# A change to a kernel

A Trainium2 kernel in raw Bass. Each change is traced through the code before it is run; then its result is given, and at the end why.

## The inputs

From the reference program:

~~~python
D_MODEL = 1024
BATCH = 1
SEQ = 2048
DEPTH = 2
GRID_W = 64
CTX_LEN = 256
HEAD_DIM = 64
ROPE_BASE = 10000.0
LN_EPS = 1e-5
A_HEADS = D_MODEL // 256
A_KV_HEADS = A_HEADS // 2
A_GROUP = A_HEADS // A_KV_HEADS
A_WIDTH = A_HEADS * HEAD_DIM
A_KV_WIDTH = A_KV_HEADS * HEAD_DIM
WINDOW = 128
B_HEADS = 3 * D_MODEL // 512
B_QK_DIM = 32
B_V_DIM = 2 * B_QK_DIM
B_QK_WIDTH = B_HEADS * 2 * B_QK_DIM
B_WIDTH = B_HEADS * B_V_DIM
Q_BLOCK = 128
C_HEADS = 3 * D_MODEL // 512
C_WIDTH = C_HEADS * HEAD_DIM
C_GATE_WIDTH = 2 * 2 * C_HEADS
CHUNK = 64
D_MIX = A_WIDTH + B_WIDTH + C_WIDTH
D_IN = 2 * A_WIDTH + 2 * A_KV_WIDTH + 2 * B_QK_WIDTH + 2 * B_WIDTH + 5 * C_WIDTH + C_GATE_WIDTH
ALPHA = (2 * DEPTH) ** 0.25
BETA = (8 * DEPTH) ** -0.25
kernel_name = "hymba_style_diffusion_hybrid_block"
_drawn_inputs = setup_inputs
def setup_inputs(seed: int = 0) -> dict:
    key = jax.random.key(seed)
    ks = jax.random.split(key, 16)
    def nrm(k, shape, s):
        return jax.random.normal(k, shape, jnp.float32) * s
    return {
        "x": nrm(ks[0], (BATCH, SEQ, D_MODEL), 1.0),
        "c": nrm(ks[1], (BATCH, D_MODEL), 1.0),
        "ctx": nrm(ks[2], (BATCH, CTX_LEN, D_MODEL), 1.0),
        "c_ctx": nrm(ks[3], (D_MODEL,), 1.0),
        "w_mod": nrm(ks[4], (DEPTH, D_MODEL, 3 * D_MODEL), 0.5 * D_MODEL ** -0.5),
        "b_mod": nrm(ks[5], (DEPTH, 3 * D_MODEL), 0.02),
        "w_in": nrm(ks[6], (DEPTH, D_MODEL, D_IN), D_MODEL ** -0.5),
        "attn_sink": nrm(ks[7], (DEPTH, A_HEADS), 0.5),
        "diff_lambda": nrm(ks[8], (DEPTH, 4, B_QK_DIM), 0.1),
        "diff_norm_g": 1.0 + nrm(ks[9], (DEPTH, B_V_DIM), 0.02),
        "mlstm_i_bias": nrm(ks[10], (DEPTH, 2, C_HEADS), 0.1),
        "mlstm_f_bias": jnp.linspace(3.0, 6.0, C_HEADS, dtype=jnp.float32) + nrm(ks[11], (DEPTH, 2, C_HEADS), 0.1),
        "mlstm_norm_g": 1.0 + nrm(ks[12], (DEPTH, C_WIDTH), 0.02),
        "w_out": nrm(ks[13], (DEPTH, D_MIX, D_MODEL), BETA * D_MIX ** -0.5),
        "ln_g": 1.0 + nrm(ks[14], (DEPTH, D_MODEL), 0.02),
        "ln_b": nrm(ks[15], (DEPTH, D_MODEL), 0.02),
    }
def setup_inputs(seed=0):
    import zlib
    import numpy as np
    out = dict(_drawn_inputs(seed))
    spreads = {}
    factors = {'ctx': 8.0,
     'c_ctx': 5.493,
     'b_mod': 8.0,
     'attn_sink': 64.0,
     'diff_lambda': 8.0,
     'diff_norm_g': 49.661,
     'mlstm_i_bias': 64.0,
     'mlstm_f_bias': 2.951,
     'mlstm_norm_g': 64.0}
    for name, (base, spread) in spreads.items():
        noise = np.random.default_rng([zlib.crc32(name.encode()), seed]).standard_normal(out[name].shape)
        drawn = base * np.exp(spread * noise) if base else spread * noise
        out[name] = jnp.asarray(drawn.astype(out[name].dtype))
    for name, factor in factors.items():
        out[name] = (out[name] * factor).astype(out[name].dtype)
    return out
~~~

## The kernel

This version passes the check below. Parts that the changes do not touch are left out, as marked.

~~~python
from contextlib import ExitStack
import numpy as np
import concourse.bass as bass
from concourse import mybir
F32 = mybir.dt.float32
BF16 = mybir.dt.bfloat16
ALU = mybir.AluOpType
ACT = mybir.ActivationFunctionType
AX = mybir.AxisListType
P = 128
DM = 1024
KT = DM // P
DEPTH = 2
SEQ, CTX = 2048, 256
TOK = SEQ + CTX
NT = TOK // P
NTL = SEQ // P
HD = 64
A_HEADS, A_KV = 4, 2
B_HEADS, B_QK = 6, 32
# ... lines 21 to 27 left out
VA, SA, VB, SB, VM, SC, NW = 0, 128, 384, 768, 1152, 1536, 1920
TILES = 16
PADTOK = TOK + 2 * WIN
LAT0, CTX0 = WIN, SEQ + 2 * WIN
TB = [(512 * b, 512) for b in range(4)] + [(SEQ, CTX)]
class Chain:
    def __init__(self, eng, sem):
        self.eng, self.sem, self.base, self.n = eng, sem, 0, 0
    def turn(self, base):
        self.base, self.n = base, 0
# ... lines 38 to 42 left out
    def __init__(self, nc, stack, io, d):
        self.nc, self.stack, self.io, self.d = nc, stack, io, d
        self.stage = 0
# ... lines 46 to 60 left out
    nc, io, d, ps = k.nc, k.io, k.d, k.ps
    with ExitStack() as st:
        sb = k.buffers(st)
# ... lines 64 to 67 left out
        w_ld, b_ld, done, added, stored, cols_ld = names["w_ld"], names["b_ld"], names["done"], names["added"], names["stored"], names["cols_ld"]
        block = st.enter_context(nc.Block())
# ... lines 70 to 104 left out
    nc, io, d, ps = k.nc, k.io, k.d, k.ps
    with ExitStack() as st:
        sb = k.buffers(st)
        wn = sb("wn", [P, NCH, KT, CW])
        xt = sb("xt", [P, 2, DM])
        hs = sb("hs", [P, 2, KT, P])
        nt = sb("nt", [P, 2, NW])
        sz = sb("sz", [P, 2, CW])
        block = st.enter_context(nc.Block())
        w_ld, x_ld, n_st = s["w_ld"], s["x_ld"], s["n_st"]
        turned, h_ready, kept = s["turned"], s["h_ready"], s["kept"]
# ... lines 116 to 125 left out
            def store(i, u):
                sp.wait_ge(n_ready, 2 * i + (u + 1))
                sp.dma_start(d["nat"][bass.ds(i * (2 * P) + u * P, P), :], nt[:, u, :]).then_inc(n_st[u], 16)
# ... lines 129 to 144 left out
            def turn(i, u, t):
                for j in range(KT):
                    tr = nc.tensor.transpose(ps[:, j // 4, (j % 4) * P:(j % 4 + 1) * P],
                                             xt[:, u, j * P:(j + 1) * P], k.ident[:])
                tr.then_inc(turned, 1)
# ... lines 150 to 247 left out
def transposed_project(k, l, hT, s, kinds, first, pairs, out):
    nc, io, d, ps = k.nc, k.io, k.d, k.ps
# ... lines 250 to 252 left out
    NB = len(TB)
    R = sum(rope) * 4
    with ExitStack() as st:
        sb = k.buffers(st)
# ... lines 257 to 263 left out
        block = st.enter_context(nc.Block())
        w_ld, tab_ld, o_st, prod, evac, rot, rot_free, done, chain = (
            s["w_ld"], s["tab_ld"], s["o_st"], s["prod"], s["evac"], s["rot"], s["rot_free"], s["done"], s["chain"])
        which = 1 if split else 0
        blocks = [(u, b) for u in range(2) for b in range(NB)]
# ... lines 269 to 276 left out
            def store(i, n, u, b):
                sp.wait_ge(done, 2 * NB * i + (n + 3))
                t0, w = TB[b]
                for dst, src in out(i, u, b, t0, w, ob[:, n % 2, :, 0:w]):
                    sp.dma_start(dst, src).then_inc(o_st[n % 2], 16)
            def turn(i, more):
                for n, (u, b) in enumerate(blocks):
                    store(i, n, u, b)
                    if b == NB - 1 and more:
                        sp.wait_ge(prod, 2 * NB * i + NB * (u + 1))
                        sp.dma_start(wt[:, u, :, :], io["w_tr"][l, bass.ds(2 * i + (first + 2 + u), 1), :, :, :]
                                     .rearrange("o p k n -> p (o k) n")).then_inc(w_ld[u], 16)
# ... lines 289 to 325 left out
            def body(i):
                for n, (u, b) in enumerate(blocks):
                    w = TB[b][1]
                    act.wait_ge(prod, 2 * NB * i + (n + 1))
                    act.wait_ge(done, 2 * NB * i + (n + 1))
                    nc.scalar.copy(qs[:, n % 2, 0:w], ps[:, b, 0:w]).then_inc(evac, 1)
# ... lines 332 to 374 left out
SV = HD + 1
PV = 2 * SV
# ... lines 377 to 379 left out
    nc, io, d, ps = k.nc, k.io, k.d, k.ps
    with ExitStack() as st:
        sb = k.buffers(st)
        gi, gf, keep, tmp, logf, b, m = (sb(n, [64, TOK]) for n in ("gi", "gf", "keep", "tmp", "logf", "b", "m"))
        stat = sb("stat", [64, 4, TOK])
        turn = sb("turn", [64, 2, 4, P])
# ... lines 386 to 388 left out
        block = st.enter_context(nc.Block())
        cleared, g_ld, v_ld, k_ld, dve_s, act_s, row_st = (
            s[n] for n in ("cleared", "g_ld", "v_ld", "k_ld", "gate_steps", "gate_exps", "row_st"))
        staged, turned, kept = s["staged"], s["turned"], s["kept"]
# ... lines 393 to 498 left out
    nc, io, d, ps = k.nc, k.io, k.d, k.ps
    with ExitStack() as st:
        sb = k.buffers(st)
        kw = sb("kw", [P, 2, 2, C_HEADS, HD])
        dec = sb("dec", [P, 2, PAIRS_C, NT])
        block = st.enter_context(nc.Block())
        d_ld, weighed, prod, stepped = s["d_ld"], s["weighed"], s["prod"], s["stepped"]
        head = [(NT - 2, NT - 1, NT - 1, NT - 2), (NT - 1, NT - 2, 0, NTL - 1)]
# ... lines 507 to 522 left out
            def body(n, u, f, b, fn, bn):
                pool.wait_ge(prod, n + 1)
                for way, c in ((0, f), (1, b)):
                    op = nc.gpsimd.tensor_tensor(
                        kw[:, u, way, :, :], knat[:, bass.ds(c, 1), :].rearrange("p o (h e) -> p (o h) e", e=HD),
                        cols[:, bass.ds(c, 1), UPDATE, way * C_HEADS:(way + 1) * C_HEADS].rearrange("p o h -> p (o h)")
                        .unsqueeze(2).to_broadcast([P, C_HEADS, HD]), ALU.mult)
                op.then_inc(weighed, 1)
# ... lines 531 to 567 left out
    nc, io, d, ps = k.nc, k.io, k.d, k.ps
    with ExitStack() as st:
        sb = k.buffers(st)
# ... lines 571 to 579 left out
        both = sb("both", [P, 2, UNITS, HD])
        yt = sb("yt", [P, 2, C_HEADS * HD])
        block = st.enter_context(nc.Block())
        (m_ld, c_ld, y_st, cleared, logits, gated, scored, mixed, intra, inter, inter_free, chain, ready, y_done) = (
            s[n] for n in ("m_ld", "c_ld", "y_st", "cleared2", "logits", "gated", "scored", "mixed", "intra", "inter",
                           "inter_free", "den_steps", "ready", "y_done"))
# ... lines 586 to 599 left out
            def store(c, u):
                sp.wait_ge(y_done, c + (1 + 2))
                sp.dma_start(d["y"][bass.ds(c * P, P), 640:DM], yt[:, u, :]).then_inc(y_st[u], 16)
# ... lines 603 to 624 left out
            def score(c, u, turn):
                pe.wait_ge(c_ld[u], 16 * LOADS * turn + 16 * LOADS)
                for p in range(PAIRS_C):
                    mm = nc.tensor.matmul(ps[:, p // 2, (p % 2) * 256:(p % 2) * 256 + 256], kt[:, u, p, :],
                                          qd[:, u, p, :, :].rearrange("p h t -> p (h t)"), start=True, stop=True)
                mm.then_inc(scored, 1)
# ... lines 631 to 647 left out
            def body(c, u, i, more):
                if more:
                    score(c + 1, 1 - u, i + u)
                    pe.wait_ge(inter_free, 2 * c + 2)
                    incoming(c + 1, 1 - u)
                    within(c + 1, 1 - u)
# ... lines 654 to 710 left out
            def body(c, u, i, more):
                if more:
                    logit(c + 1, 1 - u, i + u)
                finish(c, u)
                if more:
                    mix(c + 1, 1 - u)
# ... lines 717 to 729 left out
        sb = k.buffers(st)
# ... lines 731 to 737 left out
def window(k, l, s):
    nc, io, d, ps = k.nc, k.io, k.d, k.ps
    SCALE = HD ** -0.5
    NK = CTX + 3 * WIN
    with ExitStack() as st:
        sb = k.buffers(st)
# ... lines 744 to 751 left out
        pr = sb("pr", [P, A_HEADS, NK])
        pt = sb("pt", [P, 2, 5, 2 * P])
        mx, nm, sums, es, rs = (sb(n, [P, 2, A_HEADS]) for n in ("mx", "nm", "sums", "es", "rs"))
        ot = sb("ot", [P, 2 * P])
        yt = sb("yt", [P, 2, A_HEADS * HD])
        block = st.enter_context(nc.Block())
        c_ld, ld, y_st, cleared, scored, maxed, chain, weighed, turned, ev_a, ev_d, summed, o_out, back, y_done = (
            s[n] for n in ("c_ld", "ld", "y_st", "cleared", "scored", "maxed", "chain", "weighed", "turned", "ev_a",
                           "ev_d", "summed", "o_out", "back", "y_done"))
        banks = lambda nk: {t: (4 + t // 2, (t % 2) * 256) for t in range(5)} if nk == 5 else {0: (4, 0), 1: (5, 0)}
# ... lines 762 to 787 left out
            def store(n, u):
                sp.wait_ge(y_done, n + 1)
                sp.dma_start(d["y"][bass.ds(n * P, P), 0:A_HEADS * HD], yt[:, u, :]).then_inc(y_st[u], 16)
# ... lines 791 to 793 left out
            def turn(i, local):
                for u in range(2):
                    sp.wait_ge(summed, 4 * i + (2 * u + 4))
                    load(2 * i + (u + 2), u, local)
                    store(2 * i + u, u)
# ... lines 799 to 844 left out
            def turn_back(n):
                pe.wait_ge(o_out, n + 2)
                for h in range(2):
                    tr = nc.tensor.transpose(ps[:, 6, 256 + h * P:256 + (h + 1) * P], ot[:, h * P:(h + 1) * P], k.ident[:])
                tr.then_inc(back, 1)
# ... lines 850 to 867 left out
        def _(act):
            act.sem_inc(ev_a, 1)
            act.sem_inc(weighed, 2)
            def weigh(n, u, h, nk):
# ... lines 872 to 875 left out
                nc.scalar.activation(pr[:, h, 0:width], ps[:, 2 * (h % 2):2 * (h % 2) + 2, :].rearrange("p b t -> p (b t)")[:, 0:width],
                                     ACT.Exp, bias=nm[:, u, h:h + 1], scale=SCALE,
                                     accum_out=sums[:, u, h:h + 1]).then_inc(weighed, 1)
            def move(n, g, nk):
# ... lines 880 to 896 left out
        def _(dve):
# ... lines 898 to 906 left out
            def most(n, u, h, nk):
                dve.wait_ge(scored, 4 * n + (h + 1))
                width = NK if nk == 5 else CTX
                link(nc.vector.reduce_max(mx[:, u, h:h + 1], ps[:, 2 * (h % 2):2 * (h % 2) + 2, :].rearrange("p b t -> p (b t)")[:, 0:width], AX.X))
                nc.vector.tensor_scalar(nm[:, u, h:h + 1], mx[:, u, h:h + 1], -SCALE, nsink[:, h:h + 1],
                                        ALU.mult, ALU.min).then_inc(maxed, 1)
            def move(n, g, nk):
                dve.wait_ge(turned, 2 * n + (g + 3))
                dve.wait_ge(summed, 2 * n + (g + 1))
                if nk == 5:
                    nc.vector.tensor_copy(pt[:, g, 2:4, :].rearrange("p t q -> p (t q)"), ps[:, 5, :]).then_inc(ev_d, 1)
                else:
                    nc.vector.tensor_copy(pt[:, g, 1, :], ps[:, 5, 0:256]).then_inc(ev_d, 1)
            def take_sums(n):
                dve.wait_ge(summed, 2 * n + 4)
                dve.wait_ge(back, n) if not isinstance(n, int) or n > 0 else None
                nc.vector.tensor_copy(ot[:], ps[:, 7, 0:2 * P]).then_inc(o_out, 1)
            def finish(n, u, turn_of):
                dve.wait_ge(weighed, 4 * n + 6)
                link(nc.vector.tensor_tensor(rs[:, u, :], sums[:, u, :], es[:, u, :], ALU.add))
                link(nc.vector.reciprocal(rs[:, u, :], rs[:, u, :]))
                dve.wait_ge(back, n + 1)
                dve.wait_ge(y_st[u], turn_of)
                nc.vector.tensor_tensor(
# ... lines 931 to 933 left out
                    ALU.mult).then_inc(y_done, 1)
            def body(n, u, i, nk, mask, before):
# ... lines 936 to 938 left out
                if before:
                    move(n - 1, 1, 2 if (nk == 2 and u == 1) else 5)
                    take_sums(n - 1)
                most(n, u, 2, nk)
                most(n, u, 3, nk)
                if before:
                    finish(n - 1, 1 - u, 16 * i + 16 * u)
                move(n, 0, nk)
            def last(n, nk):
                link.turn(6 * n - 2)
                move(n - 1, 1, nk)
# ... lines 950 to 960 stand in the diff
    kk = lambda part: d["qkb"][1, part, rows, k_span]
    for dst, part, order in ((dst_q, q, ((0, 0, 1, 1), (0, 1, 2, 2))), (dst_k, kk, ((0, 1, 0, 1), (2, 2, 0, 1)))):
        for a in range(2):
            for n in range(4):
                sp.dma_start(dst(m, a)[B_QK * n:B_QK * n + B_QK], part(order[a][n])).then_inc(sem, 16)
STACK_LOADS = 32
def lambdas(k, l, s, nlam):
    nc, io = k.nc, k.io
    with ExitStack() as st:
        sb = k.buffers(st)
        lv, pv, e, li = sb("lv", [P, 4, B_QK]), sb("pv", [P, 2, B_QK]), sb("e", [P, 2]), sb("li", [P, 1])
        ld, steps, exps = s["lam_ld"], s["lam_steps"], s["lam_exps"]
        block = st.enter_context(nc.Block())
# ... lines 974 to 987 left out
        @block.scalar
        def _(act):
            act.wait_ge(steps, 2)
            nc.scalar.activation(e[:], e[:], ACT.Exp).then_inc(exps, 1)
def differential(k, l, s, nlam):
    nc, io, d, ps = k.nc, k.io, k.d, k.ps
    SCALE = B_QK ** -0.5
    with ExitStack() as st:
        sb = k.buffers(st)
        kst = sb("kst", [P, 2, 2, 2, TOK], BF16)
# ... lines 998 to 1221 stand in the diff
    QB = CTX // P
    with ExitStack() as st:
        sb = k.buffers(st)
        kst = sb("kst", [P, 2, 2, 2, CTX], BF16)
        qst = sb("qst", [P, 2, 2, 2, CTX], BF16)
        vt = sb("vt", [P, 2, QB, HD])
        pr = sb("pr", [P, QB, 2, CTX])
        pt = sb("pt", [P, QB, CTX])
        mx, nm, sums, rl = (sb(n, [P, QB, 2]) for n in ("mx", "nm", "sums", "rl"))
        cc = sb("cc", [P, QB, 1])
        ot = sb("ot", [P, CTX])
        yt = sb("yt", [P, QB, B_HEADS, HD])
        block = st.enter_context(nc.Block())
        s_ld, y_st, cleared, scored, chain, weighed, turned, summed, back = (
            s[n] for n in ("xs_ld", "xy_st", "x_cleared", "x_scored", "x_chain", "x_weighed", "x_turned", "x_summed", "x_back"))
        LOADS = STACK_LOADS + 1
        STEPS = 9
# ... lines 1239 to 1244 left out
        def _(sp):
            def load(h, u):
                for m in range(2):
                    stack_loads(sp, s_ld[u], d, lambda m, a: qst[:, u, m, a, :], lambda m, a: kst[:, u, m, a, :], h, m, ctx, ctx)
                sp.dma_start(vt[:, u, :, :], d["nat"][SEQ:TOK, bass.ds(h * HD + VB, HD)].rearrange("(c p) v -> p c v", p=P)
                             ).then_inc(s_ld[u], 16)
            for u in range(2):
                load(u, u)
            with sp.Fori(0, B_HEADS // 2 - 1) as i:
                for u in range(2):
                    sp.wait_ge(summed, 2 * i + (u + 1))
# ... lines 1256 to 1261 left out
        def _(pe):
            pe.wait_ge(cleared, 1)
            def body(h, u, i):
                pe.wait_ge(s_ld[u], 16 * LOADS * i + 16 * LOADS)
                for b in range(QB):
                    for m in range(2):
                        for a in range(2):
                            mm = nc.tensor.matmul(ps[:, b, m * CTX:(m + 1) * CTX], qst[:, u, m, a, b * P:(b + 1) * P],
# ... lines 1270 to 1272 left out
                for t in range(QB):
                    for b in range(QB):
                        tr = nc.tensor.transpose(ps[:, 2, (2 * t + b) * P:(2 * t + b + 1) * P],
# ... lines 1276 to 1278 left out
                for t in range(QB):
                    mm = nc.tensor.matmul(ps[0:HD, 3, 0:CTX], vt[:, u, t, :], pt[:, t, :], start=(t == 0), stop=(t == QB - 1))
                mm.then_inc(summed, 1)
                pe.wait_ge(chain, STEPS * h + 8)
                for b in range(QB):
                    tr = nc.tensor.transpose(ps[:, 4, b * P:(b + 1) * P], ot[:, b * P:(b + 1) * P], k.ident[:])
# ... lines 1285 to 1287 left out
        def _(act):
            def body(h, u, i):
                act.wait_ge(chain, STEPS * h + 2)
                for b in range(QB):
                    for m in range(2):
                        nc.scalar.activation(pr[:, b, m, :], ps[:, b, m * CTX:(m + 1) * CTX], ACT.Exp,
                                             bias=nm[:, b, m:m + 1], scale=SCALE,
                                             accum_out=sums[:, b, m:m + 1]).then_inc(weighed, 1)
# ... lines 1296 to 1324 left out
def output(k, l, s):
    nc, io, d, ps = k.nc, k.io, k.d, k.ps
    NH = B_HEADS + C_HEADS
    A = A_HEADS * HD
    W = 512
    with ExitStack() as st:
        sb = k.buffers(st)
# ... lines 1332 to 1336 left out
        xt, yt, gt = (sb(n, [P, 2, DM]) for n in ("xt", "yt", "gt"))
# ... lines 1338 to 1341 left out
        ot = sb("ot", [P, 2, DM])
        bn = sb("bn", [P, 2, 2, 6])
        mv, sd = sb("mv", [P, 2, 2]), sb("sd", [P, 2, 2])
        block = st.enter_context(nc.Block())
        w_ld, ld, o_st, squared, steps, roots, gains, ready, turned, moved, prod, taken, centred, done = (
            s[n] for n in ("w_ld", "ld", "o_st", "squared", "steps", "roots", "gains", "ready", "turned", "moved",
                           "prod", "taken", "centred", "done"))
# ... lines 1349 to 1367 left out
            def store(t, u, latent):
                sp.wait_ge(done, t + 3)
                sp.dma_start(d["x"][bass.ds(t * P, P), :], ot[:, u, :]).then_inc(o_st[u], 16)
                if latent:
                    sp.dma_start(k.out[bass.ds(t * P, P), :], ot[:, u, :]).then_inc(o_st[u], 16)
# ... lines 1373 to 1384 left out
            def turn(i, more):
                for u in range(2):
                    store(2 * i + u, u, True)
                    if more:
                        load(2 * i + (u + 2), u)
# ... lines 1390 to 1398 left out
            def turn(t, u):
                pe.wait_ge(ready, t + 1)
                pe.wait_ge(moved, t + 1)
                for j in range(KT):
                    tr = nc.tensor.transpose(ps[:, j // 4, (j % 4) * P:(j % 4 + 1) * P], yt[:, u, j * P:(j + 1) * P], k.ident[:])
                tr.then_inc(turned, 1)
# ... lines 1405 to 1415 left out
            def body(t, u, i, r, more):
                if more:
                    turn(t + 1, 1 - u)
                product(t, u)
# ... lines 1420 to 1438 left out
            def body(t, u, i, r, more):
                if more:
                    before(t + 1, 1 - u, i + u)
                after(t, u, i)
# ... lines 1443 to 1456 left out
            def body(t, u, i, r, more):
                if more:
                    before(t + 1, 1 - u)
                after(t, u)
            tiles(act, lambda: before(0, 0), body)
        @block.vector
        def _(dve):
# ... lines 1464 to 1468 left out
            def before(t, u, i):
                dve.wait_ge(squared, t + 1)
                link(nc.vector.reduce_sum(ss[:, u, :], sq[:, u, :, :], AX.X))
                nc.vector.tensor_scalar(ss[:, u, :], ss[:, u, :], 1.0 / HD, EPS, ALU.mult, ALU.add).then_inc(s["summed"], 1)
# ... lines 1473 to 1478 left out
            def after(t, u, r):
# ... lines 1480 to 1490 left out
                nc.vector.tensor_scalar(mv[:, u, 1:2], mv[:, u, 1:2], EPS, None, ALU.add).then_inc(s["varied"], 1)
                dve.wait_ge(s["rooted"], t + 1)
                link(nc.vector.reciprocal(sd[:, u, 1:2], sd[:, u, 0:1]))
                nc.vector.tensor_scalar(res[:, u, :], res[:, u, :], mv[:, u, 0:1], sd[:, u, 1:2],
                                        ALU.subtract, ALU.mult).then_inc(centred, 1)
# ... lines 1496 to 1498 left out
            def body(t, u, i, r, more):
                link.turn(PRE + (PRE + POST) * t if more else PRE * NT + POST * (NT - 1))
                if more:
                    before(t + 1, 1 - u, i + u)
                after(t, u, r)
                assert link.n == POST + (PRE if more else 0)
            tiles(dve, first, body)
def later_stages(k, l, stages):
    on = lambda name: stages is None or name in stages
    if on("c"):
        with ExitStack() as st:
            mlstm(k, l, k.semaphores(st, "mlstm", (
                "cleared", "g_ld", "v_ld", "gate_steps", "gate_exps", "row_st", "staged", "turned", "kept",
                "d_ld", "weighed", "prod", "stepped", "m_ld", "cleared2", "cleared3", "logits", "gated", "scored", "mixed",
                "intra", "inter", "inter_free", "den_steps", "ready", "y_done"), {"k_ld": 2, "c_ld": 2, "y_st": 2}))
    if on("a"):
        with ExitStack() as st:
            window(k, l, k.semaphores(st, "window", (
                "c_ld", "cleared", "scored", "maxed", "chain", "weighed", "turned", "ev_a", "ev_d", "summed", "o_out",
                "back", "y_done"), {"ld": 2, "y_st": 2}))
    if on("b"):
# ... lines 1520 to 1528 stand in the diff
    if on("o"):
        with ExitStack() as st:
            output(k, l, k.semaphores(st, "out", (
                "w_ld", "squared", "steps", "roots", "gains", "ready", "turned", "moved", "prod", "taken", "centred",
                "done", "scaled", "gn_ready", "summed", "varied", "rooted"), {"ld": 2, "o_st": 2}))
def more_constants():
    keep = np.ones((64, TOK), np.float32)
    keep[0:32, 0::P] = 0.0
    keep[32:64, P - 1::P] = 0.0
    t = np.arange(P)
    causal = np.stack([np.where(t[:, None] <= t[None], 0.0, NEG), np.where(t[:, None] >= t[None], 0.0, NEG)], 1)
# ... lines 1540 to 1545 left out
def setup(k):
    nc, io, d = k.nc, k.io, k.d
    with ExitStack() as st:
        sb = k.buffers(st)
        zero = sb("zero", [P, A_KV * HD])
        cols = sb("cond", [P, KT, 2])
        x_cp, c_ld, i_ld, z_st, silu, cleared = k.semaphores(
            st, "setup", ("x_copied", "cond_ld", "ident_ld", "pad_st", "silu", "cleared")).values()
        block = st.enter_context(nc.Block())
        @block.sync
        def _(sp):
            sp.dma_start(k.ident[:], io["ident"]).then_inc(i_ld, 16)
# ... lines 1558 to 1560 left out
            sp.dma_start(d["x"][0:SEQ, :], io["x"]).then_inc(x_cp, 16)
# ... lines 1562 to 1577 left out
def program(nc, io, out, d, stages):
    with ExitStack() as stack:
        k = Core(nc, stack, io, d)
        k.out = out
        k.ps = stack.enter_context(nc.psum_tensor("ps", [P, 8, 512], F32))
        k.ident = stack.enter_context(nc.sbuf_tensor("ident_sb", [P, P], F32))
        k.silu_c = stack.enter_context(nc.sbuf_tensor("silu_c", [P, KT, 2], F32))
        k.modc = stack.enter_context(nc.sbuf_tensor("modc", [P, 2, 2, KT], F32))
        setup(k)
        with nc.Fori(0, DEPTH if stages is None or "2" in stages else 1) as l:
            with ExitStack() as st:
                modulation(k, l, k.semaphores(st, "mod", ("b_ld", "done", "added", "stored", "cols_ld"), {"w_ld": 3}))
            with nc.sbuf_tensor("hT", [P, KT, TOK], F32) as hT:
# ... lines 1591 to 1616 left out
        both = np.stack([np.cos(ang.astype(np.float64)), np.sin(ang.astype(np.float64))], 1).astype(np.float32)
# ... lines 1618 to 1634 left out
    at = np.cumsum([0, 256, 128, 128, 256, 384, 384, 384, 384, 384, 384, 384, 384, 384, 24])
    qa, ka, va, za, qb, kb, vb, zb, qm, km, vm, om, zm, gm = (w[:, :, at[n]:at[n + 1]] for n in range(14))
    nat = np.concatenate([va, za, vb, zb, vm, om, zm], 2).reshape(DEPTH, KT, P, NCH, CW).transpose(0, 3, 2, 1, 4)
# ... lines 1638 to 1643 left out
    tr = np.stack(tiles, 1).reshape(DEPTH, TILES, KT, P, P).transpose(0, 1, 3, 2, 4)
# ... lines 1645 to 1656 left out
def kernel(**inputs):
# ... lines 1658 to 1661 left out
    io = {n: nc.dram_tensor(f"in_{n}", a.shape, mybir.dt.from_np(a.dtype), kind="ExternalInput").ap() for n, a in arrays.items()}
# ... lines 1663 to 1667 left out
~~~

## The check

Each version is built for the chip and then run in the instruction-level simulator with its race detector on. The run must end, and the outputs must be finite and agree with the reference within bounds. A version can fail by a data race, a semaphore race, a deadlock, NaN or inf, wrong values, a read of memory that it has not written, or a refusal by the build. The simulator fills memory that was never written with NaN and refuses most reads of bytes that still belong to an earlier tile.

## Change 1, to the kernel above

~~~diff
--- before.py
+++ after.py
@@ -950,11 +950,16 @@
                 take_sums(n - 1)
                 finish(n - 1, 1, 16 * (NT // 2))
             blocks(dve, body, last)
-GQ = 512
-GB = GQ // P
+UB = 4
+GB = 2
+GQ = GB * P
 NG = SEQ // GQ
+TURNS = SEQ // (UB * P)
+VHALF = NT // 2
+VALUE_PARTS = ((0, 5), (5, 9), (9, 14), (14, 18))
 PIECES = ((0, 4), (4, 4), (8, 4), (12, 4), (16, 2))
-HALVES = ((0, 1024, (0, 1)), (1024, TOK, (2, 3, 4)))
+MAX_PARTS = ((0, 512, (0,)), (512, 1536, (1, 2)), (1536, TOK, (3, 4)))
+EXP_PARTS = ((0, 1024, (0, 1)), (1024, 1536, (2,)), (1536, TOK, (3, 4)))
 def stack_loads(sp, sem, d, dst_q, dst_k, h, m, q_span, k_span):
     rows = bass.ds(h * (2 * B_QK) + m * B_QK, B_QK)
     q = lambda part: d["qkb"][0, part, rows, q_span]
@@ -998,224 +1003,269 @@
         qst = sb("qst", [P, 2, 2, 2, SEQ], BF16)
         vt = sb("vt", [P, NT, HD])
         pr = sb("pr", [P, 2, 2, TOK])
-        pt = sb("pt", [P, NT, GQ])
-        mx = sb("mx", [P, 2, 2, 2])
+        pt = sb("pt", [P, 2, NT, GQ])
+        mx = sb("mx", [P, 2, 4])
         nm, rl, ls = (sb(n, [P, 2, 2]) for n in ("nm", "rl", "ls"))
-        sums = sb("sums", [P, 2, 2, 2])
+        sums = sb("sums", [P, 2, 2, len(EXP_PARTS)])
         cc = sb("cc", [P, 2, 1])
-        r0, r_old = sb("r0", [P, GB]), sb("r_old", [P, GB])
-        ot = sb("ot", [P, GQ])
-        yt = sb("yt", [P, GB, HD])
+        recent = sb("recent", [P, 2 * UB])
+        ot = sb("ot", [HD, GQ])
+        yt = sb("yt", [P, 2, GB, HD])
         block = st.enter_context(nc.Block())
-        v_ready, s_ld, v_ld, y_st, cleared, scored, maxed, chain, weighed, mixed, turned, ev_a, ev_d, summed, o_out, back, y_done = (
-            s[n] for n in ("v_ready", "s_ld", "v_ld", "y_st", "cleared", "scored", "maxed", "chain", "weighed", "mixed", "turned",
-                           "ev_a", "ev_d", "summed", "o_out", "back", "y_done"))
-        STEPS = 5 * GB + 1
-        def groups(eng, body):
-            body(0, 0, 0, 0, False)
-            with eng.Fori(1, NG) as g:
-                body(0, 0, g, g, True)
-            with eng.Fori(0, NG) as g:
-                body(1, 1, g, NG + g, True)
+        s_ld, v_ld, y_st = s["s_ld"], s["v_ld"], s["y_st"]
+        v_ready, cleared, scored, maxed, chain, weighed, mixed, turned, ev_a, ev_d, half_summed, summed, o_out, back, y_done = (
+            s[n] for n in ("v_ready", "cleared", "scored", "maxed", "chain", "weighed", "mixed", "turned",
+                           "ev_a", "ev_d", "half_summed", "summed", "o_out", "back", "y_done"))
+        STEPS = 8 * UB + 1
+        MISSED = 5
+        MX, EX = len(MAX_PARTS), len(EXP_PARTS)
+        row = ps[:, 0:5, :].rearrange("p b t -> p (b t)")
+        class Turn:
+            def __init__(self, lead, tail=False):
+                self.lead, self.tail = lead, tail
+                self.blocks = range(UB + 1 if tail else UB)
+            def block(self, at):
+                return UB * self.lead + at >= 0 and (at < 0 or not self.tail)
+            def group(self, at):
+                return 2 * self.lead + at >= 0 and (at < 0 or not self.tail)
+        def turns(eng, body):
+            body(0, 0, 0, 0, Turn(0))
+            body(0, 0, 1, 1, Turn(1))
+            with eng.Fori(2, TURNS) as g:
+                body(0, 0, g, g, Turn(2))
+            with eng.Fori(0, TURNS) as g:
+                body(1, 1, g, TURNS + g, Turn(2))
             with eng.Fori(1, B_HEADS // 2) as i:
                 for u in range(2):
-                    with eng.Fori(0, NG) as g:
-                        body(2 * i + u, u, g, i * (2 * NG) + g + u * NG, True)
+                    with eng.Fori(0, TURNS) as g:
+                        body(2 * i + u, u, g, i * (2 * TURNS) + g + u * TURNS, Turn(2))
+            body(None, None, None, TURNS * B_HEADS, Turn(2, True))
         @block.sync
         def _(sp):
             def stacks(h, hs):
                 for m in range(2):
                     stack_loads(sp, s_ld, d, lambda m, a: qst[:, hs, m, a, :], lambda m, a: kst[:, hs, m, a, :],
                                 h, m, slice(0, SEQ), slice(0, TOK))
-            def values(h):
-                sp.dma_start(vt[:], d["nat"][:, bass.ds(h * HD + VB, HD)].rearrange("(c p) v -> p c v", p=P)).then_inc(v_ld, 16)
-            def store(h, g, w):
-                sp.wait_ge(y_done, w + 2)
+            def values(h, half):
+                t0 = half * VHALF
+                sp.dma_start(vt[:, t0:t0 + VHALF, :], d["nat"][t0 * P:(t0 + VHALF) * P, bass.ds(h * HD + VB, HD)]
+                             .rearrange("(c p) v -> p c v", p=P)).then_inc(v_ld[half], 16)
+            def store(h, w, g, slot):
+                sp.wait_ge(y_done, w + 1)
                 sp.dma_start(d["y"][bass.ds(g * GQ, GQ), bass.ds(h * HD + 256, HD)].rearrange("(b p) e -> p b e", p=P),
-                             yt[:]).then_inc(y_st, 16)
-            sp.sem_inc(y_st, 16)
-            values(0)
+                             yt[:, slot, :, :]).then_inc(y_st[slot], 16)
+            for slot in range(2):
+                sp.sem_inc(y_st[slot], 16)
+                values(0, slot)
             stacks(0, 0)
-            sp.wait_ge(v_ld, 16)
-            sp.sem_inc(v_ready, NG)
+            for half in range(2):
+                sp.wait_ge(v_ld[half], 16)
+                sp.sem_inc(v_ready[half], NG)
             sp.wait_ge(s_ld, 16 * STACK_LOADS)
             stacks(1, 1)
-            def head(h, hs, w0, values_next, stacks_next):
-                with sp.Fori(0, NG - 1) as g:
-                    store(h, g, w0 + g)
-                if values_next:
-                    sp.wait_ge(summed, w0 + NG)
-                    values(h + 1)
-                    if stacks_next:
-                        sp.wait_ge(s_ld, 16 * STACK_LOADS * (h + 2))
-                        stacks(h + 2, hs)
-                    sp.wait_ge(v_ld, 16 * (h + 2))
-                    sp.sem_inc(v_ready, NG)
-                store(h, NG - 1, w0 + (NG - 1))
-            head(0, 0, 0, True, True)
-            head(1, 1, NG, True, True)
-            head(2, 0, 2 * NG, True, True)
-            head(3, 1, 3 * NG, True, True)
-            head(4, 0, 4 * NG, True, False)
-            head(5, 1, 5 * NG, False, False)
-            sp.wait_ge(y_st, 16 + 16 * NG * B_HEADS)
+            for h in range(B_HEADS):
+                more = h + 1 < B_HEADS
+                with sp.Fori(0, NG // 2 - 1) as i:
+                    for u in range(2):
+                        store(h, 2 * i + (h * NG + u), 2 * i + u, u)
+                if more:
+                    sp.wait_ge(half_summed, NG * (h + 1))
+                    values(h + 1, 0)
+                store(h, h * NG + NG - 2, NG - 2, 0)
+                if more:
+                    sp.wait_ge(summed, NG * (h + 1))
+                    values(h + 1, 1)
+                    for half in range(2):
+                        sp.wait_ge(v_ld[half], 16 * (h + 2))
+                        sp.sem_inc(v_ready[half], NG)
+                if h + 2 < B_HEADS:
+                    sp.wait_ge(s_ld, 16 * STACK_LOADS * (h + 2))
+                    stacks(h + 2, h % 2)
+                store(h, h * NG + NG - 1, NG - 1, 1)
+            for slot in range(2):
+                sp.wait_ge(y_st[slot], 16 + 16 * NG * B_HEADS // 2)
         @block.tensor
         def _(pe):
-            pe.wait_ge(cleared, 1)
-            def score(n, hs, g, b, m):
-                unit = 4 * n + 2 * m
-                for half, (lo, hi, banks) in enumerate(HALVES):
-                    pe.wait_ge(weighed, unit + (half + 1))
-                    for bank in banks:
-                        w = min(512, TOK - 512 * bank)
-                        for a in range(2):
-                            mm = nc.tensor.matmul(ps[:, bank, 0:w], qst[:, hs, m, a, bass.ds(g * GQ + b * P, P)],
-                                                  kst[:, hs, m, a, 512 * bank:512 * bank + w],
-                                                  start=(a == 0), stop=(a == 1))
-                    mm.then_inc(scored, 1)
-            def turn(n, b, pieces):
+            def score(n, hs, q0, m):
+                for bank in range(5):
+                    for e, (lo, hi, banks) in enumerate(EXP_PARTS):
+                        if bank == banks[0]:
+                            pe.wait_ge(weighed, 2 * EX * n + (EX * m + e + 1))
+                    w = min(512, TOK - 512 * bank)
+                    for a in range(2):
+                        mm = nc.tensor.matmul(ps[:, bank, 0:w], qst[:, hs, m, a, bass.ds(q0, P)],
+                                              kst[:, hs, m, a, 512 * bank:512 * bank + w], start=(a == 0), stop=(a == 1))
+                    if any(bank == banks[-1] for _, _, banks in MAX_PARTS):
+                        mm.then_inc(scored, 1)
+            def turn(n, v, pieces):
                 for j in pieces:
                     t0, nt = PIECES[j]
                     if j == 0:
                         pe.wait_ge(mixed, 2 * n + 1)
+                        pe.wait_ge(ev_d, n + 1)
                     if j == 2:
                         pe.wait_ge(mixed, 2 * n + 2)
-                    if j < 4:
-                        pe.wait_ge(ev_a, 4 * n + {0: 4, 1: 3, 2: 5, 3: 6}[j])
-                    else:
-                        pe.wait_ge(ev_d, n + 1)
+                    if j > 0:
+                        pe.wait_ge(ev_a, 4 * n + j)
                     for t in range(nt):
                         tr = nc.tensor.transpose(ps[:, 5 + j % 2, t * P:(t + 1) * P],
-                                                 pr[:, b % 2, 0, (t0 + t) * P:(t0 + t + 1) * P], k.ident[:])
+                                                 pr[:, v, 0, (t0 + t) * P:(t0 + t + 1) * P], k.ident[:])
                     tr.then_inc(turned, 1)
-            def values(w):
-                pe.wait_ge(v_ready, w + 1)
-                pe.wait_ge(ev_a, 16 * w + 20)
-                pe.wait_ge(ev_d, 4 * w + 4)
-                pe.wait_ge(y_done, w + 1)
-                for t in range(NT):
-                    mm = nc.tensor.matmul(ps[0:HD, 7, 0:GQ], vt[:, t, :], pt[:, t, :], start=(t == 0), stop=(t == NT - 1))
-                mm.then_inc(summed, 1)
+            def values(w, slot, part):
+                if part == 0:
+                    pe.wait_ge(v_ready[0], w + 1)
+                    pe.wait_ge(ev_a, 8 * w + 7)
+                    pe.wait_ge(o_out, w + 1)
+                if part == 1:
+                    pe.wait_ge(ev_a, 8 * w + 9)
+                    pe.wait_ge(ev_d, 2 * w + 3)
+                if part == 2:
+                    pe.wait_ge(v_ready[1], w + 1)
+                for t in range(*VALUE_PARTS[part]):
+                    mm = nc.tensor.matmul(ps[0:HD, 7, 0:GQ], vt[:, t, :], pt[:, slot, t, :], start=(t == 0), stop=(t == NT - 1))
+                if part == 1:
+                    mm.then_inc(half_summed, 1)
+                if part == 3:
+                    mm.then_inc(summed, 1)
             def turn_back(w):
-                pe.wait_ge(o_out, w + 1)
                 for b in range(GB):
-                    tr = nc.tensor.transpose(ps[:, 7, b * P:(b + 1) * P], ot[:, b * P:(b + 1) * P], k.ident[:])
+                    tr = nc.tensor.transpose(ps[:, 5, 256 + b * HD:256 + (b + 1) * HD], ot[:, b * P:(b + 1) * P],
+                                             k.ident[0:HD, 0:HD])
                 tr.then_inc(back, 1)
-            def body(h, hs, g, w, before):
-                pe.wait_ge(s_ld, 16 * STACK_LOADS * h + 16 * STACK_LOADS)
-                for b in range(GB):
-                    n = 4 * w + b
-                    prev = b > 0 or before
-                    score(n, hs, g, b, 0)
-                    if b == 1 and before:
-                        turn_back(w - 1)
-                    if prev:
-                        turn(n - 1, b - 1, (0, 1, 2))
-                    score(n, hs, g, b, 1)
-                    if prev:
-                        turn(n - 1, b - 1, (3, 4))
-                    if b == 0 and before:
-                        values(w - 1)
-            groups(pe, body)
-            w = NG * B_HEADS
-            turn(4 * w - 1, GB - 1, range(5))
-            values(w - 1)
-            turn_back(w - 1)
+            def body(h, hs, g, w, at):
+                if not at.tail:
+                    pe.wait_ge(s_ld, 16 * STACK_LOADS * h + 16 * STACK_LOADS)
+                for b in at.blocks:
+                    n, even, gr = UB * w + b, b % 2 == 0, b // 2
+                    slot = gr % 2
+                    if not at.tail:
+                        score(n, hs, g * (UB * P) + b * P, 0)
+                    out = even and at.group(gr - 3)
+                    if at.block(b - 2):
+                        turn(n - 2, b % 2, (2, 3))
+                    if out:
+                        pe.wait_ge(o_out, 2 * w + (gr - 3 + 2))
+                    if at.block(b - 2):
+                        turn(n - 2, b % 2, (4,))
+                    if out:
+                        turn_back(2 * w + (gr - 3))
+                    if at.group(gr - 2):
+                        values(2 * w + (gr - 2), slot, 1 if even else 3)
+                    if not at.tail:
+                        score(n, hs, g * (UB * P) + b * P, 1)
+                    if at.block(b - 1):
+                        if even and at.group(gr - 3):
+                            pe.wait_ge(y_done, 2 * w + (gr - 3 + 1))
+                        turn(n - 1, (b - 1) % 2, (0, 1))
+                    if even and at.group(gr - 2):
+                        values(2 * w + (gr - 2), slot, 2)
+                    if not even and at.group(gr - 1):
+                        values(2 * w + (gr - 1), 1 - slot, 0)
+            turns(pe, body)
         @block.scalar
         def _(act):
-            act.sem_inc(weighed, 2)
-            act.sem_inc(ev_a, 4)
-            def weigh(n, b, m):
+            act.sem_inc(weighed, EX)
+            act.sem_inc(ev_a, 1)
+            def weigh(n, v, m, old):
                 act.wait_ge(maxed, 2 * n + (m + 1))
-                for half, (lo, hi, banks) in enumerate(HALVES):
-                    nc.scalar.activation(pr[:, b % 2, m, lo:hi], ps[:, 0:5, :].rearrange("p b t -> p (b t)")[:, lo:hi],
-                                         ACT.Exp, bias=nm[:, b % 2, m:m + 1], scale=SCALE,
-                                         accum_out=sums[:, b % 2, m, half:half + 1]).then_inc(weighed, 1)
-            def move(n, b, pieces):
-                for j in pieces:
-                    t0, nt = PIECES[j]
-                    act.wait_ge(turned, 5 * n + (j + 1))
-                    nc.scalar.copy(pt[:, t0:t0 + nt, b * P:(b + 1) * P],
-                                   ps[:, 5 + j % 2, 0:nt * P].rearrange("p (t q) -> p t q", q=P)).then_inc(ev_a, 1)
-            def body(h, hs, g, w, before):
-                for b in range(GB):
-                    n = 4 * w + b
-                    prev = b > 0 or before
-                    weigh(n, b, 0)
-                    if prev:
-                        if b == 1 and before:
-                            act.wait_ge(summed, w)
-                        move(n - 1, (b - 1) % GB, (0, 1))
-                    weigh(n, b, 1)
-                    if prev:
-                        move(n - 1, (b - 1) % GB, (3, 4))
-            groups(act, body)
-            move(4 * NG * B_HEADS - 1, GB - 1, (0, 1, 3, 4))
+                for e, (lo, hi, banks) in enumerate(EXP_PARTS):
+                    if m == 0 and e == EX - 1 and old:
+                        act.wait_ge(turned, 5 * (n - 2) + 5)
+                    nc.scalar.activation(pr[:, v, m, lo:hi], row[:, lo:hi], ACT.Exp, bias=nm[:, v, m:m + 1],
+                                         scale=SCALE, accum_out=sums[:, v, m, e:e + 1]).then_inc(weighed, 1)
+            def move(n, at, j):
+                t0, nt = PIECES[j]
+                act.wait_ge(turned, 5 * n + (j + 1))
+                nc.scalar.copy(pt[:, at // 2, t0:t0 + nt, (at % 2) * P:(at % 2 + 1) * P],
+                               ps[:, 5 + j % 2, 0:nt * P].rearrange("p (t q) -> p t q", q=P)).then_inc(ev_a, 1)
+            def body(h, hs, g, w, at):
+                for b in at.blocks:
+                    n, v = UB * w + b, b % 2
+                    old, last = at.block(b - 2), at.block(b - 1)
+                    if old:
+                        move(n - 2, (b - 2) % UB, 2)
+                    if not at.tail:
+                        weigh(n, v, 0, old)
+                    if old:
+                        move(n - 2, (b - 2) % UB, 3)
+                    if last:
+                        if b % 2 == 1 and at.group(b // 2 - 2):
+                            act.wait_ge(summed, 2 * w + (b // 2 - 1))
+                        move(n - 1, (b - 1) % UB, 0)
+                    if not at.tail:
+                        weigh(n, v, 1, old)
+                    if last:
+                        move(n - 1, (b - 1) % UB, 1)
+            turns(act, body)
         @block.vector
         def _(dve):
             link = Chain(dve, chain)
-            nc.vector.memset(ot[:], 0.0).then_inc(cleared, 1)
-            nc.vector.memset(r0[:], 1.0).then_inc(cleared, 1)
-            dve.wait_ge(cleared, 2)
-            dve.sem_inc(y_done, 1)
-            def most(n, b, m):
-                for half, (lo, hi, banks) in enumerate(HALVES):
-                    dve.wait_ge(scored, 4 * n + (2 * m + half + 1))
-                    op = nc.vector.reduce_max(mx[:, b % 2, m, half:half + 1],
-                                              ps[:, 0:5, :].rearrange("p b t -> p (b t)")[:, lo:hi], AX.X)
+            for counter in (ev_d, o_out, back):
+                dve.sem_inc(counter, 1)
+            nc.vector.memset(recent[:], 1.0).then_inc(cleared, 1)
+            dve.wait_ge(cleared, 1)
+            def most(n, v, m):
+                for j, (lo, hi, banks) in enumerate(MAX_PARTS):
+                    dve.wait_ge(scored, 2 * MX * n + (MX * m + j + 1))
+                    op = nc.vector.reduce_max(mx[:, m, j:j + 1], row[:, lo:hi], AX.X)
+                    if j == 1:
+                        link(op)
+                        nc.vector.tensor_scalar(mx[:, m, 3:4], mx[:, m, 0:1], mx[:, m, 1:2], None, ALU.max)
                 link(op)
-                nc.vector.tensor_scalar(nm[:, b % 2, m:m + 1], mx[:, b % 2, m, 0:1], mx[:, b % 2, m, 1:2], -SCALE,
+                nc.vector.tensor_scalar(nm[:, v, m:m + 1], mx[:, m, 2:3], mx[:, m, 3:4], -SCALE,
                                         ALU.max, ALU.mult).then_inc(maxed, 1)
-            def mix(n, b):
-                v = b % 2
-                dve.wait_ge(weighed, 4 * n + 6)
-                link(nc.vector.tensor_tensor(ls[:, v, :], sums[:, v, :, 0], sums[:, v, :, 1], ALU.add))
+            def factors(n, v, b):
+                dve.wait_ge(weighed, 2 * EX * n + 3 * EX)
+                link(nc.vector.reduce_sum(ls[:, v, :], sums[:, v, :, :], AX.X))
                 link(nc.vector.reciprocal(rl[:, v, :], ls[:, v, :]))
-                nc.vector.tensor_copy(r0[:, b:b + 1], rl[:, v, 0:1])
+                link(nc.vector.tensor_copy(recent[:, UB + b:UB + b + 1], rl[:, v, 0:1]))
                 link(nc.vector.scalar_tensor_tensor(out=cc[:, v, :], in0=ls[:, v, 0:1], scalar=nlam[:], in1=rl[:, v, 1:2],
                                                     op0=ALU.mult, op1=ALU.mult))
-                for lo, hi, _ in HALVES:
-                    nc.vector.scalar_tensor_tensor(out=pr[:, v, 0, lo:hi], in0=pr[:, v, 1, lo:hi], scalar=cc[:, v, :],
-                                                   in1=pr[:, v, 0, lo:hi], op0=ALU.mult, op1=ALU.add).then_inc(mixed, 1)
-            def move(n, b):
-                t0, nt = PIECES[2]
-                dve.wait_ge(turned, 5 * n + 3)
-                nc.vector.tensor_copy(pt[:, t0:t0 + nt, b * P:(b + 1) * P],
+            def mix(v, lo, hi):
+                nc.vector.scalar_tensor_tensor(out=pr[:, v, 0, lo:hi], in0=pr[:, v, 1, lo:hi], scalar=cc[:, v, :],
+                                               in1=pr[:, v, 0, lo:hi], op0=ALU.mult, op1=ALU.add).then_inc(mixed, 1)
+            def move(n, at):
+                t0, nt = PIECES[4]
+                dve.wait_ge(turned, 5 * n + 5)
+                nc.vector.tensor_copy(pt[:, at // 2, t0:t0 + nt, (at % 2) * P:(at % 2 + 1) * P],
                                       ps[:, 5, 0:nt * P].rearrange("p (t q) -> p t q", q=P)).then_inc(ev_d, 1)
             def take_sums(w):
                 dve.wait_ge(summed, w + 1)
-                nc.vector.tensor_copy(ot[0:HD, :], ps[0:HD, 7, :]).then_inc(o_out, 1)
-            def finish(w):
                 dve.wait_ge(back, w + 1)
-                dve.wait_ge(y_st, 16 * w + 16)
-                nc.vector.tensor_tensor(yt[:], ps[:, 7, :].rearrange("p (b t) -> p b t", b=GB)[:, :, 0:HD],
-                                        r_old[:].unsqueeze(2).to_broadcast([P, GB, HD]), ALU.mult).then_inc(y_done, 1)
-            def body(h, hs, g, w, before):
-                link.turn(w * STEPS)
-                for b in range(GB):
-                    n = 4 * w + b
-                    prev = b > 0 or before
-                    most(n, b, 0)
-                    if b == 0:
-                        link(nc.vector.tensor_copy(r_old[:], r0[:]))
-                    if b == 1 and before:
-                        take_sums(w - 1)
-                    if prev:
-                        if b == 1 and before:
-                            dve.wait_ge(summed, w)
-                        move(n - 1, (b - 1) % GB)
-                    if b == 2 and before:
-                        finish(w - 1)
-                    most(n, b, 1)
-                    mix(n, b)
-                assert link.n == STEPS
-            groups(dve, body)
-            w = NG * B_HEADS
-            link.turn(w * STEPS)
-            link(nc.vector.tensor_copy(r_old[:], r0[:]))
-            move(4 * w - 1, GB - 1)
-            take_sums(w - 1)
-            finish(w - 1)
+                nc.vector.tensor_copy(ot[:], ps[0:HD, 7, 0:GQ]).then_inc(o_out, 1)
+            def finish(w, slot, stored, r):
+                dve.wait_ge(back, w + 2)
+                dve.wait_ge(y_st[slot], stored)
+                nc.vector.tensor_tensor(yt[:, slot, :, :], ps[:, 5, 256:256 + GB * HD].rearrange("p (b e) -> p b e", e=HD),
+                                        recent[:, r:r + GB].unsqueeze(2).to_broadcast([P, GB, HD]), ALU.mult).then_inc(y_done, 1)
+            def body(h, hs, g, w, at):
+                link.turn(w * STEPS - (MISSED if at.lead else 0))
+                for b in at.blocks:
+                    n, v, gr = UB * w + b, b % 2, b // 2
+                    if not at.tail:
+                        most(n, v, 0)
+                    if at.block(b - 2):
+                        move(n - 2, (b - 2) % UB)
+                    if b % 2 == 0 and at.group(gr - 3):
+                        if b == 0:
+                            finish(2 * w - 3, 1, 16 * w - 16, UB - 1)
+                        elif b == 2:
+                            finish(2 * w - 2, 0, 16 * w, 1)
+                        else:
+                            finish(2 * w - 1, 1, 16 * w, UB - 1)
+                    if b == 0 and at.lead:
+                        link(nc.vector.tensor_copy(recent[:, 0:UB], recent[:, UB:]))
+                    if at.block(b - 1):
+                        factors(n - 1, 1 - v, b)
+                        mix(1 - v, 0, 1024)
+                    if b % 2 == 1 and at.group(gr - 2):
+                        take_sums(2 * w + (gr - 2))
+                    if not at.tail:
+                        most(n, v, 1)
+                    if at.block(b - 1):
+                        mix(1 - v, 1024, TOK)
+                assert at.tail or link.n == STEPS - (0 if at.lead else MISSED)
+            turns(dve, body)
 def differential_context(k, l, s, nlam):
     nc, io, d, ps = k.nc, k.io, k.d, k.ps
     SCALE = B_QK ** -0.5
@@ -1520,9 +1570,9 @@
         with ExitStack() as st:
             nlam = st.enter_context(k.nc.sbuf_tensor("nlam", [P, 1], F32))
             s = k.semaphores(st, "diff", (
-                "lam_ld", "lam_steps", "lam_exps", "v_ready", "s_ld", "v_ld", "y_st", "cleared", "scored", "maxed",
-                "chain", "weighed", "mixed", "turned", "ev_a", "ev_d", "summed", "o_out", "back", "y_done", "xy_st",
-                "x_cleared", "x_scored", "x_chain", "x_weighed", "x_turned", "x_summed", "x_back"), {"xs_ld": 2})
+                "lam_ld", "lam_steps", "lam_exps", "s_ld", "cleared", "scored", "maxed",
+                "chain", "weighed", "mixed", "turned", "ev_a", "ev_d", "half_summed", "summed", "o_out", "back", "y_done", "xy_st",
+                "x_cleared", "x_scored", "x_chain", "x_weighed", "x_turned", "x_summed", "x_back"), {"v_ready": 2, "v_ld": 2, "y_st": 2, "xs_ld": 2})
             lambdas(k, l, s, nlam)
             differential(k, l, s, nlam)
             differential_context(k, l, s, nlam)
~~~

### Trace

1. The hunks in order.
- Constants: `GQ` goes 512 to 256 and `NG` 4 to 8. `UB = 4` and `TURNS = 4` are new, as are three-way `MAX_PARTS` and `EXP_PARTS`.
- Buffers: `pt` gains two slots. `mx` becomes [P,2,4], and `sums` has three parts. `recent` replaces `r0`/`r_old`, `ot` has 64 partitions, and `yt` has two slots.
- `Turn`/`turns`: two-block software pipeline with a tail call.
- Sync: values load in halves. `v_ld`, `v_ready` and `y_st` become pairs, and `half_summed` is new.
- Tensor: `turn_back` moves to bank 5, columns 256:384. The value product is cut into four parts in bank 7.
- Scalar: three exponentials per unit, and moves of pieces 0 to 3.
- Vector: three-part max, `factors`, split `mix`, move of piece 4, `take_sums`, `finish`.
- Semaphore list: three scalar names go, `half_summed` and three pairs arrive.

2. Space. `pt` was 18*512*4 = 36864 B and is now 2*18*256*4 = 36864 B. `yt` goes from 4*64*4 to 2*2*64*4, the same 1024 B. `ot` shrinks and `recent` is 32 B. There is no growth that matters.

3. Logit banks. `weighed` starts at 3. For unit q = 2n+m, part e waits for 3q+e+1, which is part e of unit q-1. The waits stand at banks 0, 2 and 3, each ahead of that part's first write. `scored` rises after banks 0, 2 and 4, and `most` waits for 6n+3m+j+1. Every max and exp range starts on a 512-column boundary. An exponential follows `maxed`, hence all three maxima. Banks 0 to 4 are ordered.

4. Chain count. `most` links twice per call, so four per block. `factors` links four times. Four blocks give 32 and the `recent` shift adds 1: STEPS = 33. The first turn lacks one `factors` (4) and the shift (1), so MISSED = 5. At w=1 the base is 33-5 = 28, and the tail uses the same formula. Does the final `nm` read `mx[:, m, 3:4]` stale? That write is followed by the third reduction, and `link(op)` sits on that reduction. In-order Vector completion puts the small write before it.

5. Pair buffer `pr`. Block n reuses the slot of n-2. Exponential parts 0 and 1 cover columns 0:1536, which pieces 0 to 2 read. `move(n - 2, ..., 2)` waits for turned 5(n-2)+3 just before. Part 2 waits for 5(n-2)+5. The second map was consumed by both mixes of n-2, which those transposes waited for through `mixed`. `sums` and `nm` follow the same chain. No overwrite arrives early.

6. Transposes. `ev_a` starts at 1 and is 4n+j+2 after piece j. Piece 1 waits for 4n+1, meaning piece 3 of n-1 is out of bank 6. Piece 2 waits for 4n+2, piece 0 out of bank 5. Piece 3 waits for 4n+3, piece 1 out. Piece 4 waits for 4n+4, piece 2 out. Piece 0 waits for ev_d n+1, meaning piece 4 of n-1 is out. Where a `finish` read is pending in bank 5, y_done is also waited for before piece 0.

7. Value product. Part 0 of group W reads tiles 0 to 4 and waits for ev_a 8W+7, piece 1 of block 2W+1. Part 1 waits for 8W+9 (piece 3) and ev_d 2W+3 (both piece 4 moves). `o_out` starts at 1, so W+1 means group W-1 has left bank 7. Slots: group gr-1 uses 1-slot and group gr-2 uses slot, matching `at // 2`. Before ACT rewrites a `pt` slot it waits for summed 2w+gr-1, the group two back. The Vector move into that slot follows turned for piece 4, which follows ACT's piece 2, so it inherits the wait.

8. `recent`. At turn w, b=0, before the shift, entries 3 and 4 hold blocks 2 and 3 of turn w-2, and `finish(2w-3)` uses r=3. After the shift, entries 1 and 2 hold blocks 0 and 1 of turn w-1, used with r=1. In the tail, b=0 writes block 3 into entry 4, and b=4 reads entries 3 and 4. The reciprocals are the right ones. At w=1 group -1 is skipped. The initial memset covers every entry that is shifted unwritten.

9. Output and values on Sync. `finish(2w-2)` waits for y_st[0] 16w = 16+16(w-1) and `finish(2w-3)` for 16w-16, each covering the previous store of its slot. Each slot ends at 16+384 = 400. `values(h+1, 0)` waits for half_summed 8(h+1), after tiles 0 to 8 were read. Half 1 waits for `summed`. Could Sync block the PE at a head change? Sync needs y_done for group NG-2. Vector gives it at the even block before the odd block where PE waits for `v_ready`. The last `summed` also precedes that part 0 in PE order. The loop stays open. `stacks(h+2)` waits for `summed` and for all earlier loads.

10. Initial counters. Vector adds one to `ev_d`, `o_out` and `back`. The first PE `back` increment needs `o_out` from Vector's first `take_sums`, issued later on Vector, so the two writers are ordered. `take_sums(W)` waits for back W+1, so `ot` is free; `finish(W)` waits for W+2.

11. Bank 5 under `turn_back`. PE issues piece 4 (columns 0:256), whose last transpose raises `turned`, then writes columns 256:384. Vector's `move` waits for only that `turned` and reads 0:256. Is there an order between the second write and this read? None is printed: for this `turn_back`, `back` is first waited for in the later `finish`. The Trainium skill's PSUM page says a TensorE write and a VectorE read of one bank and quadrant at the same moment collide even on disjoint columns. The bytes are disjoint. The two 64-column transposes sit directly behind piece 4, because `o_out` is waited for before it, so the exposed window is short. In the tail Vector has no `most` first and may already be waiting. This stays a real hazard by timing, not closed by a wait.

12. Tail and operands. Block indices 0 to 4 drain, among others, pieces 2 to 4 of both last blocks, parts 0 to 3 of the last group, and its `turn_back`. `g` and `h` are None but unused there. `ot` [64,128] with `k.ident[0:HD, 0:HD]` gives [128,64] outputs. Dropping the `ot` memset leaves no unwritten read, since all 64 rows are copied. The total of semaphores cannot be formed from the printed lines.

13. Weighing. All byte-level dependencies, counts and the head change close. The riskiest access is `turn_back` beside the piece 4 `move` in bank 5. Only disjoint columns and back-to-back PE issue protect it, with no semaphore. If it is caught, a data race appears at the first `turn_back`, or in the tail. With every other edge exact, a narrow pass is forecast, and the bank conflict is the main alternative.

Verdict before the run: it passes the check (chance of passing: 57 in 100).

### Result

The version failed with a data race.

~~~text
PsumBankConflict: PSUM bank conflict (core 0): DVE READ(ps) and the earlier PE WRITE(ps) both use PSUM bank 5, partitions 0-31, and nothing orders them: the earlier instruction is PE instruction #3397 and engine DVE is only synchronized with PE instructions through #3395.
Prior Instruction I-6854 :  PE Matmult out=[dt.float32@ps_set+2880:[[4096, 128], [1, 64]]] in=[dt.float32@ident_sb_set:[[128, 64], [1, 64]], dt.float32@ot_24_set+128:[[256, 64], [1, 128]]] start_tensor_calc=True stop_tensor_calc=True is_transpose=True tile_size=(64, 128) tile_position=(0, 0)  update:S[diff_back_22]++1
Current Instruction I-10234 : DVE TensorCopy wait:S[diff_turned_22]>=25 out=[dt.float32@pt_24_set+4096:[[9216, 128], [256, 2], [1, 128]]] in=[dt.float32@ps_set+2560:[[4096, 128], [1, 256]]]  update:S[diff_ev_d_22]++1
~~~

## Trying a fix

Step 11 found it. PE #3397, at ps+2880 and raising `diff_back_22`, is the second transpose of `turn_back`; the DVE copy from ps+2560 is `move`, released at turned 25 and covering PE only through #3395. That Vector move must wait for the following `turn_back`.

~~~diff
--- before.py
+++ after.py
@@ -1245,4 +1245,6 @@
                     if not at.tail:
                         most(n, v, 0)
+                    if b % 2 == 0 and at.group(gr - 3):
+                        dve.wait_ge(back, 2 * w + (gr - 1))
                     if at.block(b - 2):
                         move(n - 2, (b - 2) % UB)
~~~

For group W = 2w+gr-3 the wait asks for W+2, exactly the count after `turn_back(W)`. PE takes its `o_out` wait before piece 4, so nothing there needs the delayed move and no cycle forms. The next `back` increment needs a later `take_sums`. Odd blocks have no `turn_back`; in the tail, later ones follow `take_sums`. No space or chain count changes. A fault hidden behind this one is the remaining risk, so a pass is likely. Chance of passing: 81 in 100.

The patched version failed with a data race.

~~~text
RaceCondition: Single-core race (core 0)
WRITE(recent_24) without proper synchronization with prior op READ(recent_24) which is DVE instruction #1518, but this WRITE is only synchronized with DVE instructions through #1515.
Prior Instruction I-10346 : DVE TensorTensor wait:S[diff_y_st1_22]>=R[DVE_tmp_10343] out=[dt.float32@yt_24_set+128:[[256, 128], [1, 128]]] in=[dt.float32@ps_set+2816:[[4096, 128], [1, 128]], dt.float32@recent_24_set+3:[[8, 128], [1, 2], [0, 64]]] op=AluOpType.mult  update:S[diff_y_done_22]++1
Current Instruction I-10347 : DVE TensorCopy out=[dt.float32@recent_24_set:[[8, 128], [1, 4]]] in=[dt.float32@recent_24_set+4:[[8, 128], [1, 4]]]  update:S[diff_chain_22]++1
~~~

### A second try, on top of the first

The bank conflict is gone; a second fault that it hid shows. DVE #1518 is `finish(2 * w - 3, 1, 16 * w - 16, UB - 1)`, reading `recent` at 3 and 4. The next Vector instruction is the shift copy, which writes elements 0 to 3, so element 3 may change under the read. Step 8 checked the values but not this overlap: `finish` raises only `y_done`, its wait on `y_st` stands before its read, and Vector is ordered only through #1515. The change's new shift directly behind `finish` set it off. The shift must wait for that `finish`: W = 2w-3 raises `y_done` to W+1 = 2w-2. The turn with w = 1 has no such `finish` and needs none. The reads at elements 1 and 2 and other rewrites of `mx`, `ls`, `rl` and `cc` have linked steps between.

~~~diff
--- before.py
+++ after.py
@@ -1257,4 +1257,6 @@
                             finish(2 * w - 1, 1, 16 * w, UB - 1)
                     if b == 0 and at.lead:
+                        if at.group(gr - 3):
+                            dve.wait_ge(y_done, 2 * w - 2)
                         link(nc.vector.tensor_copy(recent[:, 0:UB], recent[:, UB:]))
                     if at.block(b - 1):
~~~

Only Vector raises `y_done`, and `finish(2w-3)` is already issued when the wait stands, so the count 2w-2 is reached and no deadlock arises. The next increment comes later on Vector. `STEPS` and `MISSED` are untouched because the wait is no link, and the tail takes the same path. Remaining risk: another same-engine overlap or a later semaphore race that these two stops hid; recounting the Vector buffers shows none. Chance of passing: 82 in 100.

The patched version passed the check.

The runs confirm that both orders were missing; the patched version was not run on a chip. Both patches are waits and cure the faults. The first holds Vector's piece 4 move until both back transposes end; the second holds the shift behind `finish`. The tail runs the same lines of `body`, so it needs no wait of its own. The remark that linked steps guard the other buffers rests on left-out `Chain` lines.

## Why change 1 failed

The deciding rule for bank 5 is in the first message and in the Trainium skill's PSUM page: two engines on one bank and quadrant must be ordered, even at disjoint columns. The kernel before the change was protected because its back transposes wrote bank 7.

The same page measures such collisions as error 1004 with wrong reads. A chip run can be harmed when the short window overlaps; this pair was not run there.

The second fault has its rule in the second message: a write over bytes that an earlier instruction of the same engine reads needs a wait on a count raised by that reader or by a later compute instruction of that engine, directly or through another engine's waits, or an explicit drain between the two. Program order on Vector is not accepted for it. Before the change, `link(nc.vector.tensor_copy(r_old[:], r0[:]))` stood at the first block and `finish` at the third. Linked steps of `most` and `mix` lay between the read of `r_old` and its next rewrite.

The trace in hindsight. Step 11 found the exact pair and the missing wait, but called it "a real hazard by timing". Step 13 then said "Only disjoint columns and back-to-back PE issue protect it". Neither protects: the page step 11 cites says that disjoint columns still collide, and back-to-back issue places the PE write just where Vector's read begins.

The order is missing on every schedule, because `turned` precedes both back transposes and `back` is awaited only after `move`. The forecast should have been a bank conflict at w=1, b=2, where `at.group(-2)` first holds with a lead of 1.

Step 8 asked whether `finish` reads the right reciprocals, not whether the shift behind it may write yet. Step 13's "All byte-level dependencies, counts and the head change close" therefore went too far. The patched version needed a wait there as well.

Step 4 holds: the `link(op)` on the third reduction stands between the small write and its read.

To carry over. When new PE writes are placed in a PSUM bank that another engine reads, check for each read either that the count the reader awaits, directly or through another engine's waits, is raised by the last of the writes before it, by a later compute instruction of PE or by an explicit drain after it, or that the writes wait until the read has ended. Disjoint columns in the same quadrant do not excuse a missing wait. On one engine too, check each rewrite of a buffer against the last read of the same bytes, not only whether the values are right.
